# A change to a kernel

A Trainium2 kernel in Tile for eight cores. Each change is traced through the code before it is run; then its result is given, and at the end why.

## The inputs

From the reference program:

~~~python
D_MODEL = 1024
BATCH = 1
SEQ = 256
DEPTH = 2
HEAD_DIM = 64
Q_BLOCK = 128
A_HEADS = 4
A_QK = A_HEADS * 2 * HEAD_DIM
A_V = A_HEADS * 2 * HEAD_DIM
B_HEADS = 8
B_W = B_HEADS * HEAD_DIM
GRID_W = 64
NA_ROWS_MAX = 8
NA_COLS = 16
C_HEADS = 8
C_W = C_HEADS * HEAD_DIM
C_CONFIGS = ((128, 1), (512, 4), (2048, 16))
T5_BUCKETS = 32
T5_MAX_DIST = 1024
T5_HEADS = A_HEADS + C_HEADS
D_FF = 2816
N_BRANCH = 3
IN_SPLITS = [A_QK, A_QK, A_V, B_W, B_W, B_W, C_W, C_W, C_W]
IN_COLS = sum(IN_SPLITS) + N_BRANCH * D_MODEL
EPS = 1e-6
kernel_name = "hybrid_gated_diff_na_dilated_encoder"
_drawn_inputs = setup_float32
def setup_float32(seed: int = 0) -> dict:
    key = jax.random.key(0)
    ks = jax.random.split(key, 26)
    nrm = lambda k, shape, s: jax.random.normal(k, shape, jnp.float32) * s
    gain = lambda k, shape: 1.0 + 0.05 * jax.random.normal(k, shape, jnp.float32)
    D = D_MODEL
    return {
        "x": nrm(ks[0], (BATCH, SEQ, D), 1.0),
        "g_ff1": gain(ks[1], (DEPTH, D)),
        "w1_ff1": nrm(ks[2], (DEPTH, D, D_FF), D ** -0.5),
        "w3_ff1": nrm(ks[3], (DEPTH, D, D_FF), D ** -0.5),
        "w2_ff1": nrm(ks[4], (DEPTH, D_FF, D), D_FF ** -0.5),
        "g_mix": gain(ks[5], (DEPTH, D)),
        "w_in": nrm(ks[6], (DEPTH, D, IN_COLS), D ** -0.5),
        "lam_q1": nrm(ks[7], (DEPTH, HEAD_DIM), 0.1),
        "lam_k1": nrm(ks[8], (DEPTH, HEAD_DIM), 0.1),
        "lam_q2": nrm(ks[9], (DEPTH, HEAD_DIM), 0.1),
        "lam_k2": nrm(ks[10], (DEPTH, HEAD_DIM), 0.1),
        "subln_g": gain(ks[11], (DEPTH, 2 * HEAD_DIM)),
        "na_rpb": nrm(ks[12], (DEPTH, B_HEADS, 2 * NA_ROWS_MAX - 1, 2 * NA_COLS - 1), 0.5),
        "t5_table": nrm(ks[13], (T5_BUCKETS, T5_HEADS), 0.5),
        "w_br_a": nrm(ks[14], (DEPTH, A_V, D), A_V ** -0.5),
        "w_br_b": nrm(ks[15], (DEPTH, B_W, D), B_W ** -0.5),
        "w_br_c": nrm(ks[16], (DEPTH, C_W, D), C_W ** -0.5),
        "w_o": nrm(ks[17], (DEPTH, D, D), D ** -0.5),
        "g_ff2": gain(ks[18], (DEPTH, D)),
        "w1_ff2": nrm(ks[19], (DEPTH, D, D_FF), D ** -0.5),
        "w3_ff2": nrm(ks[20], (DEPTH, D, D_FF), D ** -0.5),
        "w2_ff2": nrm(ks[21], (DEPTH, D_FF, D), D_FF ** -0.5),
        "g_final": gain(ks[22], (D,)),
    }
def setup_float32(seed=0):
    import zlib
    import numpy as np
    out = dict(_drawn_inputs(seed))
    spreads = {}
    factors = {'lam_q2': 5.341}
    for name, (base, spread) in spreads.items():
        noise = np.random.default_rng([zlib.crc32(name.encode()), seed]).standard_normal(out[name].shape)
        drawn = base * np.exp(spread * noise) if base else spread * noise
        out[name] = __import__('jax').numpy.asarray(drawn.astype(out[name].dtype))
    for name, factor in factors.items():
        out[name] = (out[name] * factor).astype(out[name].dtype)
    return out
def setup_inputs():
    return {k: jnp.asarray(v).astype(jnp.bfloat16) for k, v in setup_float32(0).items()}
~~~

## The kernel

This version passes the check below. Parts that the changes do not touch are left out, as marked.

~~~python
import math
from contextlib import ExitStack
import ml_dtypes
import numpy as np
import concourse.bass as bass
from concourse import mybir
BF = mybir.dt.bfloat16
F32 = mybir.dt.float32
I32 = mybir.dt.int32
ALU = mybir.AluOpType
ACT = mybir.ActivationFunctionType
AX = mybir.AxisListType
GROUPS = [list(range(8))]
NEG = -1.0e30
EPS = 1e-6
MAGIC = 1597463007
CORES = ("core_a", "core_b", "hbm")
def input_shard_spec():
    cols = (None, None, CORES)
    rows = (None, CORES, None)
    return {
        "w1_ff1": cols, "w3_ff1": cols, "w2_ff1": rows,
        "w1_ff2": cols, "w3_ff2": cols, "w2_ff2": rows,
        "w_o": rows,
        "g_mix": (None, CORES), "g_ff2": (None, CORES),
    }
def t5_buckets(rel):
    rel = np.asarray(rel)
    n = np.abs(rel)
    nf = np.maximum(n, 1).astype(np.float32)
    large = 8 + (np.log(nf / np.float32(8)) / np.float32(math.log(1024 / 8)) * np.float32(8)).astype(np.int32)
    large = np.minimum(large, 15)
    return np.where(rel > 0, 16, 0) + np.where(n < 8, n, large)
def constants():
    parts, at = [], {}
    def put(name, a):
        full = np.zeros((128, a.shape[1]), np.float32)
        full[: a.shape[0]] = a
        at[name] = (sum(p.shape[1] for p in parts), a.shape[1])
        parts.append(full)
    eye = np.eye(128, dtype=np.float32)
# ... lines 42 to 54 left out
    mult = (np.abs(rel) <= 64) * 1 + (rel % 4 == 0) * 1 + (rel % 16 == 0) * 1
    logc = np.where(mult > 0, np.log(np.maximum(mult, 1)), NEG).astype(np.float32)
    hi = logc.astype(ml_dtypes.bfloat16).astype(np.float32)
    hot = (t5_buckets(rel)[None] == np.arange(32)[:, None]).astype(np.float32)
    hot = np.concatenate([hot, hi[None], (logc - hi)[None]], 0)
    return np.concatenate(parts, 1).astype(ml_dtypes.bfloat16), at, hot.astype(ml_dtypes.bfloat16)
def kernel(tc, ins, outs):
    nc = tc.nc
    out = outs[0]
    V, S, T = nc.vector, nc.scalar, nc.tensor
    table, at, hot_np = constants()
    table_d = nc.inline_tensor(table, name="ctab")
    hot_d = nc.inline_tensor(hot_np, name="chot")
    with ExitStack() as st:
        wp = st.enter_context(tc.sbuf_pool(name="weights", bufs=1))
        ap = st.enter_context(tc.sbuf_pool(name="acts", bufs=1))
        rp = st.enter_context(tc.sbuf_pool(name="rot", bufs=2))
        r1 = st.enter_context(tc.sbuf_pool(name="half", bufs=1))
        pm = st.enter_context(tc.psum_pool(name="pm", bufs=3))
        py = st.enter_context(tc.psum_pool(name="py", bufs=2))
        px = st.enter_context(tc.psum_pool(name="px", bufs=3))
        dp = st.enter_context(tc.tile_pool(name="dram", bufs=1, space=bass.MemoryType.DRAM))
# ... lines 77 to 79 left out
        def bank(pool=pm, tag="mm"):
            return pool.tile([128, 512], F32, name=tag)
        x_nat = [r1.tile([128, 8, 128], BF, name=f"ball{t}")[:].rearrange("p k r -> p (k r)") for t in range(2)]
        grow = ap.tile([1, 1024], BF, name="grow")
        S.dma_start(out=grow[:], in_=ins["g_ff1"][0:1, :])
        for t in range(2):
            nc.sync.dma_start(out=x_nat[t], in_=ins["x"][0, 128 * t:128 * t + 128, :])
        ctab = ap.tile([128, table.shape[1]], BF, name="ctab")
        eye = ap.tile([128, 128], BF, name="eye")
        S.dma_start(out=eye[:], in_=table_d[:, 0:128])
        small = nc.gpsimd.dma_start
        pidp = nc.gpsimd.partition_id()
        hot = ap.tile([34, 512], BF, name="hot")
        S.dma_start(out=hot[:], in_=hot_d[:, :])
        tab2 = ap.tile([34, 2], BF, name="tab2")
        V.memset(tab2[:, 0:1], 0.0)
        V.memset(tab2[:, 1:2], 1.0)
        small(out=tab2[0:32, 0:1], in_=ins["t5_table"][:, bass.ds(pidp // 2, 1)])
        small(out=tab2[0:32, 1:2], in_=ins["t5_table"][:, bass.ds(pidp + 4, 1)])
        def const(name, p=128):
            if name == "eye":
                return eye[0:p, :]
            o, n = at[name]
            return ctab[0:p, o:o + n]
        throttled = []
        def load(dst, src, throttle=True):
            i = nc.sync.dma_start(out=dst, in_=src)
            if throttle and len(throttled) >= 3:
                tc.add_manual_dep(i.ins, throttled[-3].ins.name, mybir.DependencyInfo(mybir.DependencyClass.Sync, mybir.DependencyReason.DATA), reason="few loads in flight")
            throttled.append(i)
            return i
        W, zeroed = {}, []
        def load_ff(name, l, first=False):
            w1 = wp.tile([128, 8, 352], BF, name=f"w1_{name}{l}")
            w3 = wp.tile([128, 8, 352], BF, name=f"w3_{name}{l}")
            w2 = wp.tile([128, 3, 1024], BF, name=f"w2_{name}{l}")
            s1 = ins[f"w1_{name}"][l].rearrange("(k p) f -> p k f", p=128)
            s3 = ins[f"w3_{name}"][l].rearrange("(k p) f -> p k f", p=128)
            for q in range(2):
                ks = slice(4 * q, 4 * q + 4)
                load(w1[:, ks, :], s1[:, ks, :], not first)
                load(w3[:, ks, :], s3[:, ks, :], not first)
            s2 = ins[f"w2_{name}"][l]
            load(w2[:, 0:2, :], s2[0:256, :].rearrange("(c p) d -> p c d", p=128), not first)
            load(w2[0:96, 2, :], s2[256:352, :], not first)
            W[name, l] = (w1, w3, w2)
        def load_mix(l):
            w = wp.tile([128, 8, 1152], BF, name=f"win{l}")
            src = ins["w_in"][l].rearrange("(k p) c -> p k c", p=128)
            wv = w[:, :, 0:768].rearrange("p k (t c) -> p k t c", t=3)
            ha = pid // 2
            for t in (1, 0, 2):
                load(wv[:, :, t, 0:128], src[:, :, bass.ds(ha * 128 + 512 * t, 128)])
                load(wv[:, :, t, 128:192], src[:, :, bass.ds(pid * 64 + 1536 + 512 * t, 64)])
                load(wv[:, :, t, 192:256], src[:, :, bass.ds(pid * 64 + 3072 + 512 * t, 64)])
            for n in range(3):
                load(w[:, :, 768 + 128 * n:896 + 128 * n], src[:, :, bass.ds(pid * 128 + 4608 + 1024 * n, 128)])
            wa = wp.tile([128, 4, 128], BF, name=f"wa{l}")
            wb = wp.tile([128, 8, 128], BF, name=f"wb{l}")
            zeroed.append(wb[64:128, :, :])
            load(wb[0:64, :, :], ins["w_br_b"][l, :, bass.ds(pid * 128, 128)].rearrange("(h p) d -> p h d", p=64))
            wc = wp.tile([128, 8, 128], BF, name=f"wc{l}")
            zeroed.append(wc[0:64, :, :])
            load(wc[64:128, :, :], ins["w_br_c"][l, :, bass.ds(pid * 128, 128)].rearrange("(h p) d -> p h d", p=64))
            load(wa[:], ins["w_br_a"][l, :, bass.ds(pid * 128, 128)].rearrange("(h p) d -> p h d", p=128))
            wo = wp.tile([128, 1024], BF, name=f"wo{l}")
            load(wo[:], ins["w_o"][l])
            W["mix", l] = (w, wa, wb, wc, wo)
        load_ff("ff1", 0, first=True)
        fhl = ap.tile([2, 2, 512], BF, name="fhl")
        fd = dp.tile([4, 512], BF, name="fd")
        x_own = ap.tile([128, 2, 128], BF, name="x_own")
        gown = ap.tile([128, 8], BF, name="gown")
        lam_in = ap.tile([128, 2, 4, 64], BF, name="lam_in")
        bias_b = ap.tile([128, 2, 2, 4, 64], BF, name="bias_b")
        bias_a = ap.tile([64, 2, 256], BF, name="bias_a")
        bias_c = ap.tile([128, 2, 2, 256], BF, name="bias_c")
        gfin = ap.tile([128, 128], BF, name="gfin")
        GI = {("mix", 0): 0, ("mix", 1): 1, ("ff2", 0): 2, ("ff2", 1): 3, ("ff1", 1): 4}
        def small_loads():
            small(out=gown[:, 0:2], in_=ins["g_mix"][:, :].rearrange("l p -> p l"))
            small(out=gown[:, 4:5], in_=ins["g_ff1"][1, bass.ds(pidp * 128, 128)].unsqueeze(1))
            small(out=x_own[:], in_=ins["x"][0, :, bass.ds(pidp * 128, 128)].rearrange("(t p) d -> p t d", p=128))
            small(out=gown[:, 2:4], in_=ins["g_ff2"][:, :].rearrange("l p -> p l"))
            small(out=gown[:, 5:7], in_=ins["subln_g"][:, :].rearrange("l p -> p l"))
            small(out=ctab[:], in_=table_d[:, :])
            small(out=fd[:].rearrange("(a b) f -> a b f", a=2), in_=fhl[:])
            src = fd[0:1, bass.ds((1 - pidp % 2) * 64, 256)]
            small(out=bias_a[:], in_=bass.AP(tensor=src.tensor, offset=src.offset, ap=[[1, 64], [128, 2], [1, 256]]))
            fda = fd[:]
            for b in range(2):
                small(out=bias_c[:, :, b, :], in_=bass.AP(tensor=fda.tensor, offset=fda.offset + (2 + b) * 512, ap=[[1, 128], [128, 2], [1, 256]]))
            rpb = ins["na_rpb"]
            for half in range(2):
                for P in range(2):
                    src = rpb[0].flatten()[bass.ds(pidp * 465 + (6 - 2 * half + P) * 31 - 48, 1)]
                    for l in range(2):
                        small(out=bias_b[64 * P:64 * P + 64, l, half, :, :], in_=bass.AP(tensor=src.tensor, offset=src.offset + 3720 * l, ap=[[1, 64], [31, 4], [1, 64]]))
            for i, nm in enumerate(("lam_q1", "lam_k1", "lam_q2", "lam_k2")):
                small(out=lam_in[:, :, i, :], in_=ins[nm][:, :].partition_broadcast(128))
            gf = ins["g_final"]
            small(out=gfin[:], in_=bass.AP(tensor=gf[:].tensor, offset=gf[:].offset, ap=[[0, 16], [128, 8], [1, 128]]))
        ones = ap.tile([128, 128], BF, name="ones")
        V.memset(ones[:], 1.0)
        def rsqrt_cols(v, rows=128):
            y = rp.tile([128, 1], F32, name="rs_y")[0:rows]
            t = rp.tile([128, 1], F32, name="rs_t")[0:rows]
            V.tensor_scalar(y.bitcast(I32), v.bitcast(I32), -0.5, float(MAGIC), op0=ALU.mult, op1=ALU.add)
            for i in range(2):
                V.tensor_scalar(t, y, v, y, op0=ALU.mult, op1=ALU.mult)
                V.tensor_scalar(t, t, -0.5, 1.5, op0=ALU.mult, op1=ALU.add)
                if i == 0:
                    V.tensor_tensor(y, t, y, op=ALU.mult)
            return y, t
        def mean_eps(total, n):
            v = rp.tile([128, 1], F32, name="rs_v")
            V.tensor_scalar(v[:], total, 1.0 / n, EPS, op0=ALU.mult, op1=ALU.add)
            return v[:]
        class Norm:
            pass
        def row_scales(nm, v, column=False):
            y, t = rsqrt_cols(v)
            dg = rp.tile([128, 128], BF, name="diag")
            V.tensor_scalar(dg[:], const("eye"), y, t, op0=ALU.mult, op1=ALU.mult)
            bp = bank(px, "x")
            T.matmul(bp[:, 0:128], ones[:], dg[:], start=True, stop=True)
            bc = rp.tile([128, 128], F32, name="bc")
            S.copy(bc[:], bp[:, 0:128])
            nm.bc = bc
            if column:
                nm.rs = rp.tile([128, 1], F32, name="rs")
                V.tensor_tensor(nm.rs[:], y, t, op=ALU.mult)
        N = [Norm(), Norm()]
        gb = [bank(py, "y"), bank(py, "y")]
        for q in range(2):
            T.matmul(gb[q][:], ones[0:1, :], grow[:, 512 * q:512 * q + 512], start=True, stop=True)
        for t in range(2):
            h = rp.tile([128, 8, 128], BF, name=f"xall{t}")
            xg0 = rp.tile([128, 8, 128], BF, name=f"ya{t}")[:].rearrange("p k r -> p (k r)")
            for q in range(2):
                V.tensor_tensor(xg0[:, 512 * q:512 * q + 512], x_nat[t][:, 512 * q:512 * q + 512], gb[q][:], op=ALU.mult)
                b = bank()
                for k in range(4):
                    T.matmul(b[:, 128 * k:128 * k + 128], xg0[:, 512 * q + 128 * k:512 * q + 128 * k + 128], const("eye"), start=k == 0, stop=k == 3)
                S.copy(h[:, 4 * q:4 * q + 4, :].rearrange("p k r -> p (k r)"), b[:])
            N[t].x = h
            if t == 0:
                fps = bank(px, "x")
                T.matmul(fps[0:2, :], tab2[:], hot[:], start=True, stop=True)
                V.tensor_copy(fhl[:, 0, :], fps[0:2, :])
                V.tensor_tensor(fhl[:, 1, :], fps[0:2, :], fhl[:, 0, :], op=ALU.subtract)
                small_loads()
        for t in range(2):
            ssq = rp.tile([128, 1], F32, name="ssq")
            junk = r1.tile([128, 8, 128], BF, name=f"y{t}")[:].rearrange("p k r -> p (k r)")
            S.activation(junk, x_nat[t], ACT.Square, accum_out=ssq[:])
            N[t].ssq = ssq
        load_mix(0)
        load_ff("ff2", 0)
        load_ff("ff1", 1)
        load_mix(1)
        load_ff("ff2", 1)
        xres = [ap.tile([128, 128], F32, name=f"xres{t}") for t in range(2)]
        gvec = ap.tile([128, 8], F32, name="gvec")
        gscale = ap.tile([128, 8], F32, name="gscale")
        def own_residual():
            V.tensor_copy(gvec[:, 0:7], gown[:, 0:7])
            b = bank(px, "x")
            for t in range(2):
                T.matmul(b[:, 128 * t:128 * t + 128], x_own[:, t, :], const("eye"), start=t == 0, stop=t == 1)
            for t in range(2):
                V.tensor_copy(xres[t][:], b[:, 128 * t:128 * t + 128])
        coef = ap.tile([128, 2], F32, name="coef")
        gsub = ap.tile([128, 2], F32, name="gsub")
        def tables():
            bb = bias_b[:].rearrange("p l h r k -> p (l h r) k")
            V.tensor_tensor(bb, bb, const("keep").unsqueeze(1).to_broadcast([128, 16, 64]), op=ALU.mult)
            V.tensor_tensor(bb, bb, const("drop").unsqueeze(1).to_broadcast([128, 16, 64]), op=ALU.add)
            V.tensor_scalar(sel[:, bass.ds(pidv * 128, 128)], const("eye"), 4.0, None, op0=ALU.mult)
            for l in range(2):
                lam_init = 0.8 - 0.6 * math.exp(-0.3 * l)
                pr = ap.tile([128, 2, 64], F32, name=f"lampr{l}")
                sm = ap.tile([128, 4], F32, name=f"lamsm{l}")
                V.tensor_tensor(pr[:], lam_in[:, l, 0:4:2, :], lam_in[:, l, 1:4:2, :], op=ALU.mult)
                V.reduce_sum(sm[:, 0:2], pr[:], axis=AX.X)
                S.activation(sm[:, 2:4], sm[:, 0:2], ACT.Exp)
                V.memset(coef[:, l:l + 1], 1.0)
                V.tensor_scalar(coef[64:128, l:l + 1], sm[64:128, 3:4], sm[64:128, 2:3], -lam_init, op0=ALU.subtract, op1=ALU.add)
                V.tensor_scalar(gsub[:, l:l + 1], gvec[:, 5 + l:6 + l], 1.0 - lam_init, None, op0=ALU.mult)
        class Exchange:
            def __init__(self, scale, gcol):
                self.scale, self.gcol = scale, gcol
                self.ya = [rp.tile([128, 8, 128], BF, name=f"ya{t}") for t in range(2)]
                self.xall = [rp.tile([128, 8, 128], BF, name=f"xall{t}") for t in range(2)]
                self.sall = [rp.tile([128, 8, 1], F32, name=f"sall{t}") for t in range(2)]
                outs = [z[:] for t in range(2) for z in (self.ya[t], self.xall[t], self.sall[t])]
                self.ctx = tc.collective(replica_groups=GROUPS, shared_outs=outs, sems=6)
                self.cc = self.ctx.__enter__()
            def send(self, t, y):
                cc = self.cc
                inc = cc.remote_dma_broadcast_einops(self.ya[t][:], y[:], remote_sem=cc.sems[t], rearrange="R p S f -> S p R f")
                cc.wait_inc(cc.sems[t], inc, acquire=[self.ya[t][:]])
            def sum(self, t):
                cc = self.cc
                b = bank(px, "x")
                for r in range(8):
                    T.matmul(b[:, 0:128], const("eye"), self.ya[t][:, r, :], start=r == 0, stop=r == 7)
                V.scalar_tensor_tensor(xres[t][:], b[:, 0:128], self.scale, xres[t][:], op0=ALU.mult, op1=ALU.add)
                xg = r1.tile([128, 128], BF, name=f"xg{t}")
                V.tensor_scalar(xg[:], xres[t][:], gvec[:, self.gcol:self.gcol + 1], None, op0=ALU.mult)
                sq = r1.tile([128, 128], BF, name=f"sq{t}")
                S.activation(sq[:], xres[t][:], ACT.Square)
                inc = cc.remote_dma_broadcast_einops(self.xall[t][:], xg[:], remote_sem=cc.sems[2 + t], repeat="R p f -> S p R f")
                cc.wait_inc(cc.sems[2 + t], inc, acquire=[self.xall[t][:]])
                N[t] = Norm()
                N[t].x, N[t].sq = self.xall[t], sq
            def stat(self, t):
                cc = self.cc
                sp = bank(px, "x")
                T.matmul(sp[:, 0:1], N[t].sq[:], ones[:, 0:1], start=True, stop=True)
                ss = r1.tile([128, 1], F32, name=f"ss{t}")
                V.tensor_copy(ss[:], sp[:, 0:1])
                inc = cc.remote_dma_broadcast_einops(self.sall[t][:], ss[:], remote_sem=cc.sems[4 + t], repeat="R p f -> S p R f")
                cc.wait_inc(cc.sems[4 + t], inc, acquire=[self.sall[t][:]])
            def close(self):
                self.ctx.__exit__(None, None, None)
            def scales(self, t, column=False):
                j = rp.tile([128, 8], F32, name="rs_j")
                v = rp.tile([128, 1], F32, name="rs_v")
                V.tensor_scalar(j[:], self.sall[t][:, :, 0], 1.0 / 1024, EPS / 8, op0=ALU.mult, op1=ALU.add, accum_out=v[:])
                row_scales(N[t], v[:], column)
        FC = (128, 128, 96)
        def ff(name, l, t, hooks={}, last=False, kparts=1):
            run = lambda k: [f() for f in hooks.get(k, ())]
            w1, w3, w2 = W[name, l]
            h = N[t].x
            bs = [bank() for c in range(3)]
            gs = []
            def up(c, j, k0, k1):
                n = FC[c]
                for k in range(k0, k1):
                    T.matmul(bs[c][0:n, 128 * j:128 * j + 128], (w1, w3)[j][:, k, 128 * c:128 * c + n], h[:, k, :], start=(k == 0 and j == 0), stop=(k == 7 and j == 1))
            def act(c):
                n = FC[c]
                s = rp.tile([128, 2, 128], BF, name="s")
                V.tensor_tensor(s[0:n], bs[c][0:n, 0:256].rearrange("p (a r) -> p a r", a=2), N[t].bc[0:n].unsqueeze(1).to_broadcast([n, 2, 128]), op=ALU.mult)
                th = rp.tile([128, 128], F32, name="th")
                S.activation(th[0:n], s[0:n, 0, :], ACT.Tanh, scale=0.5)
                u = rp.tile([128, 128], BF, name="u")
                V.tensor_tensor(u[0:n], s[0:n, 0, :], s[0:n, 1, :], op=ALU.mult)
                g = rp.tile([128, 128], BF, name=f"g{c}")
                V.scalar_tensor_tensor(g[0:n], th[0:n], 1.0, u[0:n], op0=ALU.add, op1=ALU.mult)
                gs.append(g)
            if kparts > 1:
                for c in range(3):
                    for j in range(2):
                        up(c, j, 0, 4)
            k0 = 0 if kparts == 1 else 4
            ys = [bank(py, "y"), bank(py, "y")]
            if last:
                xb = rp.tile([128, 128], BF, name="xb")
                V.tensor_copy(xb[:], xres[t][:])
                for q in range(2):
                    T.matmul(ys[q][:], xb[:], sel[:, 512 * q:512 * q + 512], start=True, stop=False)
            for j in range(2):
                up(0, j, k0, 8)
            run("up0")
            for j in range(2):
                up(1, j, k0, 8)
            run("up1")
            act(0)
            up(2, 0, k0, 8)
            run("mid")
            act(1)
            up(2, 1, k0, 8)
            run("up2")
            act(2)
            if not last:
                for c in range(3):
                    for j in range(8):
                        T.matmul(ys[j // 4][:, 128 * (j % 4):128 * (j % 4) + 128], w2[0:FC[c], c, 128 * j:128 * j + 128], gs[c][0:FC[c], :], start=(c == 0 and j % 4 == 0), stop=(c == 2 and j % 4 == 3))
            else:
                for c in range(3):
                    for q in range(2):
                        T.matmul(ys[q][:], gs[c][0:FC[c], :], w2[0:FC[c], c, 512 * q:512 * q + 512], start=False, stop=c == 2)
            run("down")
            return evac_y(ys, t)
        def evac_y(ys, t):
            y = r1.tile([128, 8, 128], BF, name=f"y{t}")
            S.copy(y[:, 0:4, :].rearrange("p k r -> p (k r)"), ys[0][:])
            V.tensor_copy(y[:, 4:8, :].rearrange("p k r -> p (k r)"), ys[1][:])
            return y
        qa = ap.tile([128, 2, 128], BF, name="qa")
        qb = ap.tile([128, 2, 128], BF, name="qb")
        qc = ap.tile([128, 2, 128], BF, name="qc")
        vt = ap.tile([128, 2, 384], BF, name="vt")
        kt = ap.tile([128, 2, 256], BF, name="kt")
        sel = ap.tile([128, 1024], BF, name="sel")
        for z in zeroed[0:2] + [qa[:], qb[:], qc[:], vt[:]] + zeroed[2:4] + [sel[:]]:
            nc.gpsimd.memset(z, 0.0)
        def qkv(l, t, hooks):
            w = W["mix", l][0]
            h = N[t].x
            b = bank()
            order = (256, 384, 0, 128)
            for i, c0 in enumerate(order):
                for k in range(8):
                    T.matmul(b[:, c0:c0 + 128], w[:, k, c0:c0 + 128], h[:, k, :], start=(i == 0 and k == 0), stop=(i == 3 and k == 7))
            hooks[0]()
            bv = bank()
            for k in range(8):
                T.matmul(bv[:, 0:256], h[:, k, :], w[:, k, 512:768], start=k == 0, stop=k == 7)
            hooks[1]()
            bc, rs = N[t].bc, N[t].rs
            V.tensor_tensor(kt[:, :, 128 * t:128 * t + 128], b[:, 256:512].rearrange("p (a r) -> p a r", a=2), bc[:].unsqueeze(1).to_broadcast([128, 2, 128]), op=ALU.mult)
            par = pidv % 2
            for m in range(2):
                ps = slice(64 * m, 64 * m + 64)
                V.scalar_tensor_tensor(qa[ps, t, 64 * m:64 * m + 64], b[ps, bass.ds(par * 64, 64)], 0.125, bc[ps, bass.ds(par * 64, 64)], op0=ALU.mult, op1=ALU.mult)
            V.scalar_tensor_tensor(qb[0:64, t, :], b[0:64, 128:256], 0.125, bc[0:64], op0=ALU.mult, op1=ALU.mult)
            V.scalar_tensor_tensor(qc[64:128, t, :], b[64:128, 128:256], 0.125, bc[64:128], op0=ALU.mult, op1=ALU.mult)
            S.activation(vt[:, t, 0:192], bv[:, 0:192], ACT.Copy, scale=rs[:, 0:1])
            S.activation(vt[:, t, 320:384], bv[:, 192:256], ACT.Copy, scale=rs[:, 0:1])
        def gates(l, t):
            w = W["mix", l][0]
            h = N[t].x
            b = bank()
            for n in range(3):
                for k in range(8):
                    T.matmul(b[:, 128 * n:128 * n + 128], w[:, k, 768 + 128 * n:896 + 128 * n], h[:, k, :], start=(n == 0 and k == 0), stop=(n == 2 and k == 7))
            return b
        def gates_act(t, b):
            z = r1.tile([128, 3, 128], BF, name=f"z{t}")
            V.tensor_tensor(z[:], b[:, 0:384].rearrange("p (n r) -> p n r", n=3), N[t].bc[:].unsqueeze(1).to_broadcast([128, 3, 128]), op=ALU.mult)
            tg = r1.tile([128, 384], F32, name=f"tg{t}")
            S.activation(tg[:], z[:].rearrange("p n r -> p (n r)"), ACT.Tanh, scale=0.5)
            return tg
        def scores_a(l, t):
            b = bank()
            T.matmul(b[:, 0:256], const("flip2", 64), bias_a[:, 1 - t, :], start=True, stop=False)
            T.matmul(b[:, 0:256], qa[:, t, :], kt[:, 0, :], start=False, stop=True)
            return b
        def scores_bc(l, t):
            b = bank(py, "y")
            T.matmul(b[:, 0:256], const("flip"), bias_b[:, l, t, :, :].rearrange("p r k -> p (r k)"), start=True, stop=False)
            T.matmul(b[:, 256:512], const("flip"), bias_c[:, 1 - t, 0, :], start=False, stop=False)
            T.matmul(b[:, 256:512], const("flip"), bias_c[:, 1 - t, 1, :], start=False, stop=False)
            T.matmul(b[:, 0:256], qb[:, t, :], kt[:, 1, :], start=False, stop=False)
            T.matmul(b[:, 256:512], qc[:, t, :], kt[:, 1, :], start=False, stop=True)
            return b
        def row_max(b, n, name):
            mx = rp.tile([128, 2], F32, name="mx" + name)
            V.reduce_max(mx[:, 0:n], b[:, 0:256 * n].rearrange("p (a k) -> p a k", a=n), axis=AX.X)
            nm = rp.tile([128, 2], F32, name="nm" + name)
            V.tensor_scalar(nm[:, 0:n], mx[:, 0:n], -1.0, None, op0=ALU.mult)
            return nm
        def exps(b, nm, n, name):
            p = rp.tile([128, n, 256], BF, name="p" + name)
            den = rp.tile([128, 2], F32, name="den" + name)
            for i in range(n):
                S.activation(p[:, i, :], b[:, 256 * i:256 * i + 256], ACT.Exp, bias=nm[:, i:i + 1], scale=1.0, accum_out=den[:, i:i + 1])
            return p, den
        def inverse(den, n, name):
            rd = rp.tile([128, 2], F32, name="rd" + name)
            V.reciprocal(rd[:, 0:n], den[:, 0:n])
            return rd
        def turn_a(l, p, den):
            rd = inverse(den, 1, "a")
            da = rp.tile([128, 64], BF, name="da")
            V.tensor_scalar(da[:], const("eye2"), rd[:, 0:1], coef[:, l:l + 1], op0=ALU.mult, op1=ALU.mult)
            b = bank()
            for kh in range(2):
                T.matmul(b[:, 64 * kh:64 * kh + 64], p[:, 0, 128 * kh:128 * kh + 128], da[:], start=kh == 0, stop=kh == 1)
            return b
        def turn_bc(p, den):
            rd = inverse(den, 2, "b")
            db = rp.tile([128, 2, 128], BF, name="db")
            for i in range(2):
                V.tensor_scalar(db[:, i, :], const("eye"), rd[:, i:i + 1], None, op0=ALU.mult)
# ... lines 459 to 462 left out
            sb = rp.tile([128, 512], BF, name="sb")
            S.copy(sb[:], pt[:])
            return sb
        def values_bc(t, sb):
            ob = bank(px, "x")
            for kh in range(2):
                for i in range(2):
                    T.matmul(ob[:, 0:128], vt[:, kh, 128 + 128 * i:256 + 128 * i], sb[:, 256 * kh + 128 * i:256 * kh + 128 * i + 128], start=(kh == 0 and i == 0), stop=(kh == 1 and i == 1))
            o = r1.tile([128, 128], BF, name=f"obc{t}")
            S.copy(o[:], ob[:, 0:128])
            return o
        def values_a(turned):
            sa = rp.tile([128, 2, 2, 64], BF, name="sa")
# ... lines 476 to 480 left out
            on = rp.tile([128, 128], BF, name="on")
            sq = rp.tile([128, 128], BF, name="sqa")
            ss = rp.tile([128, 1], F32, name="ssa")
# ... lines 484 to 486 left out
        def norm_a(l, on, ss):
            y, t = rsqrt_cols(mean_eps(ss[:], 128))
            dg = rp.tile([128, 128], BF, name="dga")
            V.tensor_scalar(dg[:], const("eye"), y, t, op0=ALU.mult, op1=ALU.mult)
            bt = bank(px, "x")
            T.matmul(bt[:, 0:128], on[:], dg[:], start=True, stop=True)
            o = r1.tile([128, 128], BF, name="oa")
            V.tensor_scalar(o[:], bt[:, 0:128], gsub[:, l:l + 1], None, op0=ALU.mult)
            return o
        def merge(l, t, oa, obc, tg):
            _, wa, wb, wc, wo = W["mix", l]
            b = bank()
            for i, w in enumerate((wb, wc)):
                for h in range(8):
                    T.matmul(b[:, 128 + 128 * i:256 + 128 * i], w[:, h, :], obc[:, h, :], start=(i == 0 and h == 0), stop=False)
            yield
            for h in range(4):
                T.matmul(b[:, 0:128], wa[:, h, :], oa[:, 2 * h:2 * h + 2, 64 * t:64 * t + 64], start=False, stop=h == 3)
            gm = rp.tile([128, 384], F32, name="gm")
            V.scalar_tensor_tensor(gm[:], tg[:], 1.0, b[:, 0:384], op0=ALU.add, op1=ALU.mult)
            m1 = rp.tile([128, 128], F32, name="m1")
            m = rp.tile([128, 128], BF, name="m")
            V.tensor_tensor(m1[:], gm[:, 0:128], gm[:, 128:256], op=ALU.add)
            V.tensor_tensor(m[:], m1[:], gm[:, 256:384], op=ALU.add)
            yield
            ys = [bank(py, "y"), bank(py, "y")]
            for j in range(8):
                T.matmul(ys[j // 4][:, 128 * (j % 4):128 * (j % 4) + 128], wo[:, 128 * j:128 * j + 128], m[:], start=j % 4 == 0, stop=j % 4 == 3)
            yield evac_y(ys, t)
        def ff_stage(name, l, pend, gcol, summed=False):
            if pend:
                hooks = {"up1": [lambda: pend.scales(0)]}
                if not summed:
                    hooks["up1"].append(lambda: pend.sum(1))
                    hooks["mid"] = [lambda: pend.stat(1)]
            else:
                hooks = {"up1": [lambda: row_scales(N[0], mean_eps(N[0].ssq[:], 1024))]}
            y = ff(name, l, 0, hooks, kparts=1 if pend else 2)
            if pend:
                pend.close()
            X = Exchange(0.25, gcol)
            X.send(0, y)
            hooks = {"up0": [lambda: pend.scales(1)] if pend else [lambda: row_scales(N[1], mean_eps(N[1].ssq[:], 1024)), own_residual], "up1": [lambda: X.sum(0)], "mid": [lambda: X.stat(0)]}
            y = ff(name, l, 1, hooks)
            X.send(1, y)
            return X
        def mix_stage(l, X):
            qkv(l, 0, (lambda: X.sum(1), lambda: (X.scales(0, True), X.stat(1), X.close())))
            g0 = gates(l, 0)
            tg = [gates_act(0, g0)]
            qkv(l, 1, (lambda: X.scales(1, True), lambda: None))
            sa = [scores_a(l, t) for t in range(2)]
            sb = [scores_bc(l, t) for t in range(2)]
            na = [row_max(sa[t], 1, "a") for t in range(2)]
            nb = [row_max(sb[t], 2, "b") for t in range(2)]
            pa = [exps(sa[t], na[t], 1, "a") for t in range(2)]
            pb = [exps(sb[t], nb[t], 2, "b") for t in range(2)]
            g1 = gates(l, 1)
            ta = [turn_a(l, *pa[t]) for t in range(2)]
            on, ss = values_a(ta)
            sb0 = turn_bc(*pb[0])
            sb1 = turn_bc(*pb[1])
            oa = norm_a(l, on, ss)
            ob = [values_bc(0, sb0), values_bc(1, sb1)]
            tg.append(gates_act(1, g1))
            oall = r1.tile([128, 8, 128], BF, name="oall")
            ball = [r1.tile([128, 8, 128], BF, name=f"ball{t}") for t in range(2)]
            with tc.collective(replica_groups=GROUPS, shared_outs=[oall[:], ball[0][:], ball[1][:]], sems=3) as cc:
                for i, (dst, src) in enumerate(((ball[0], ob[0]), (ball[1], ob[1]), (oall, oa))):
                    inc = cc.remote_dma_broadcast_einops(dst[:], src[:], remote_sem=cc.sems[i], repeat="R p f -> S p R f")
                    cc.wait_inc(cc.sems[i], inc, acquire=[dst[:]])
            X = Exchange(0.5, GI["ff2", l])
            ms = [merge(l, t, oall, ball[t], tg[t]) for t in range(2)]
            for i in range(2):
                for m in ms:
                    next(m)
            for t in range(2):
                X.send(t, next(ms[t]))
            for t in range(2):
                X.sum(t)
            for t in range(2):
                X.stat(t)
            return X
        X = ff_stage("ff1", 0, None, GI["mix", 0])
        tables()
        X = mix_stage(0, X)
        X = ff_stage("ff2", 0, X, GI["ff1", 1], summed=True)
        X = ff_stage("ff1", 1, X, GI["mix", 1])
        X = mix_stage(1, X)
        fya = [rp.tile([128, 8, 128], BF, name=f"ya{t}") for t in range(2)]
        fall = [rp.tile([128, 8, 128], BF, name=f"xall{t}") for t in range(2)]
        X.close()
        ysend = [ff("ff2", 1, 0, {"up1": [lambda: X.scales(0)]}, last=True)]
        with tc.collective(replica_groups=GROUPS, shared_outs=[z[:] for z in fya + fall], sems=4) as cc:
            def send(t):
                inc = cc.remote_dma_broadcast_einops(fya[t][:], ysend[t][:], remote_sem=cc.sems[t], rearrange="R (S p) c f -> S (p c) R f")
                cc.wait_inc(cc.sems[t], inc, acquire=[fya[t][:]])
            def finish(t):
                b = bank(px, "x")
                for r in range(8):
                    T.matmul(b[:, 0:128], const("eye"), fya[t][:, r, :], start=r == 0, stop=r == 7)
                fq = rp.tile([128, 128], BF, name="fq")
                fs = rp.tile([128, 1], F32, name="fs")
                S.activation(fq[:], b[:, 0:128], ACT.Square, scale=0.25, accum_out=fs[:])
                fsb = rp.tile([128, 1], BF, name="fsb")
                V.tensor_copy(fsb[:], fs[:])
                fr = rp.tile([128, 1], BF, name="fr")
                V.tensor_tensor(fr[:], fs[:], fsb[:], op=ALU.subtract)
                sp = bank(px, "x")
                T.matmul(sp[:, 0:1], const("blk"), fsb[:], start=True, stop=False)
                T.matmul(sp[:, 0:1], const("blk"), fr[:], start=False, stop=True)
                xf = rp.tile([128, 128], F32, name="xf")
                V.scalar_tensor_tensor(xf[:], b[:, 0:128], 0.25, gfin[:], op0=ALU.mult, op1=ALU.mult)
                y, r = rsqrt_cols(mean_eps(sp[:, 0:1], 1024))
                fo = rp.tile([128, 128], BF, name="fo")
                V.tensor_scalar(fo[:], xf[:], y, r, op0=ALU.mult, op1=ALU.mult)
                inc = cc.remote_dma_broadcast_einops(fall[t][:], fo[:], remote_sem=cc.sems[2 + t], repeat="R p f -> S p R f")
                cc.wait_inc(cc.sems[2 + t], inc, acquire=[fall[t][:]])
            send(0)
            ysend.append(ff("ff2", 1, 1, {"up0": [lambda: X.scales(1)], "up1": [lambda: finish(0)]}, last=True))
            send(1)
            finish(1)
        for t in range(2):
            dst = out[0, 128 * t:128 * t + 128, :].rearrange("(r p) (c f) -> (p c) r f", r=8, c=8)
            nc.sync.dma_start(out=dst, in_=fall[t][:])
~~~

## The check

Each version is built for the chip and then run in the instruction-level simulator with its race detector on. The run must end, and the outputs must be finite and agree with the reference within bounds. A version can fail by a data race, a semaphore race, a deadlock, NaN or inf, wrong values, a read of memory that it has not written, or a refusal by the build. The simulator fills memory that was never written with NaN and refuses most reads of bytes that still belong to an earlier tile. Tile gives a tile its slot at its first write; tiles of one tag take their slots in the order in which the code first writes them, while other ready work may be reordered; a deadlock over slots is found when the kernel is built.

## Change 1, to the kernel above

~~~diff
--- before.py
+++ after.py
@@ -108,7 +108,21 @@
                 tc.add_manual_dep(i.ins, throttled[-3].ins.name, mybir.DependencyInfo(mybir.DependencyClass.Sync, mybir.DependencyReason.DATA), reason="few loads in flight")
             throttled.append(i)
             return i
-        W, zeroed = {}, []
+        W = {}
+        qa = ap.tile([128, 2, 128], BF, name="qa")
+        qb = ap.tile([128, 2, 128], BF, name="qb")
+        qc = ap.tile([128, 2, 128], BF, name="qc")
+        vt = ap.tile([128, 2, 384], BF, name="vt")
+        kt = ap.tile([128, 2, 256], BF, name="kt")
+        sel = ap.tile([128, 1024], BF, name="sel")
+        wbc = [[wp.tile([128, 8, 128], BF, name=f"{z}{l}") for z in ("wb", "wc")] for l in range(2)]
+        ones = ap.tile([128, 128], BF, name="ones")
+        V.memset(ones[:], 1.0)
+        for z in (qa[:], qb[:], qc[:], vt[:], sel[:]):
+            V.memset(z, 0.0)
+        for l in range(2):
+            V.memset(wbc[l][0][64:128, :, :], 0.0)
+            V.memset(wbc[l][1][0:64, :, :], 0.0)
         def load_ff(name, l, first=False):
             w1 = wp.tile([128, 8, 352], BF, name=f"w1_{name}{l}")
             w3 = wp.tile([128, 8, 352], BF, name=f"w3_{name}{l}")
@@ -132,14 +146,13 @@
                 load(wv[:, :, t, 0:128], src[:, :, bass.ds(ha * 128 + 512 * t, 128)])
                 load(wv[:, :, t, 128:192], src[:, :, bass.ds(pid * 64 + 1536 + 512 * t, 64)])
                 load(wv[:, :, t, 192:256], src[:, :, bass.ds(pid * 64 + 3072 + 512 * t, 64)])
+            if l == 0:
+                bias_loads()
             for n in range(3):
                 load(w[:, :, 768 + 128 * n:896 + 128 * n], src[:, :, bass.ds(pid * 128 + 4608 + 1024 * n, 128)])
             wa = wp.tile([128, 4, 128], BF, name=f"wa{l}")
-            wb = wp.tile([128, 8, 128], BF, name=f"wb{l}")
-            zeroed.append(wb[64:128, :, :])
+            wb, wc = wbc[l]
             load(wb[0:64, :, :], ins["w_br_b"][l, :, bass.ds(pid * 128, 128)].rearrange("(h p) d -> p h d", p=64))
-            wc = wp.tile([128, 8, 128], BF, name=f"wc{l}")
-            zeroed.append(wc[0:64, :, :])
             load(wc[64:128, :, :], ins["w_br_c"][l, :, bass.ds(pid * 128, 128)].rearrange("(h p) d -> p h d", p=64))
             load(wa[:], ins["w_br_a"][l, :, bass.ds(pid * 128, 128)].rearrange("(h p) d -> p h d", p=128))
             wo = wp.tile([128, 1024], BF, name=f"wo{l}")
@@ -156,31 +169,34 @@
         bias_c = ap.tile([128, 2, 2, 256], BF, name="bias_c")
         gfin = ap.tile([128, 128], BF, name="gfin")
         GI = {("mix", 0): 0, ("mix", 1): 1, ("ff2", 0): 2, ("ff2", 1): 3, ("ff1", 1): 4}
-        def small_loads():
-            small(out=gown[:, 0:2], in_=ins["g_mix"][:, :].rearrange("l p -> p l"))
+        def own_loads():
             small(out=gown[:, 4:5], in_=ins["g_ff1"][1, bass.ds(pidp * 128, 128)].unsqueeze(1))
             small(out=x_own[:], in_=ins["x"][0, :, bass.ds(pidp * 128, 128)].rearrange("(t p) d -> p t d", p=128))
-            small(out=gown[:, 2:4], in_=ins["g_ff2"][:, :].rearrange("l p -> p l"))
-            small(out=gown[:, 5:7], in_=ins["subln_g"][:, :].rearrange("l p -> p l"))
-            small(out=ctab[:], in_=table_d[:, :])
-            small(out=fd[:].rearrange("(a b) f -> a b f", a=2), in_=fhl[:])
-            src = fd[0:1, bass.ds((1 - pidp % 2) * 64, 256)]
-            small(out=bias_a[:], in_=bass.AP(tensor=src.tensor, offset=src.offset, ap=[[1, 64], [128, 2], [1, 256]]))
-            fda = fd[:]
-            for b in range(2):
-                small(out=bias_c[:, :, b, :], in_=bass.AP(tensor=fda.tensor, offset=fda.offset + (2 + b) * 512, ap=[[1, 128], [128, 2], [1, 256]]))
             rpb = ins["na_rpb"]
             for half in range(2):
                 for P in range(2):
                     src = rpb[0].flatten()[bass.ds(pidp * 465 + (6 - 2 * half + P) * 31 - 48, 1)]
                     for l in range(2):
                         small(out=bias_b[64 * P:64 * P + 64, l, half, :, :], in_=bass.AP(tensor=src.tensor, offset=src.offset + 3720 * l, ap=[[1, 64], [31, 4], [1, 64]]))
+        def gain_loads():
+            q = nc.sync.dma_start
+            q(out=gown[:, 0:2], in_=ins["g_mix"][:, :].rearrange("l p -> p l"))
+            q(out=gown[:, 2:4], in_=ins["g_ff2"][:, :].rearrange("l p -> p l"))
+            q(out=gown[:, 5:7], in_=ins["subln_g"][:, :].rearrange("l p -> p l"))
+            q(out=fd[:].rearrange("(a b) f -> a b f", a=2), in_=fhl[:])
+            src = fd[0:1, bass.ds((1 - pidp % 2) * 64, 256)]
+            small(out=bias_a[:], in_=bass.AP(tensor=src.tensor, offset=src.offset, ap=[[1, 64], [128, 2], [1, 256]]))
+        def bias_loads():
+            nc.sync.dma_start(out=ctab[:], in_=table_d[:, :])
+            fda = fd[:]
+            for b in range(2):
+                nc.sync.dma_start(out=bias_c[:, :, b, :], in_=bass.AP(tensor=fda.tensor, offset=fda.offset + (2 + b) * 512, ap=[[1, 128], [128, 2], [1, 256]]))
+        def lambda_loads():
             for i, nm in enumerate(("lam_q1", "lam_k1", "lam_q2", "lam_k2")):
-                small(out=lam_in[:, :, i, :], in_=ins[nm][:, :].partition_broadcast(128))
+                nc.sync.dma_start(out=lam_in[:, :, i, :], in_=ins[nm][:, :].partition_broadcast(128))
+        def final_loads():
             gf = ins["g_final"]
-            small(out=gfin[:], in_=bass.AP(tensor=gf[:].tensor, offset=gf[:].offset, ap=[[0, 16], [128, 8], [1, 128]]))
-        ones = ap.tile([128, 128], BF, name="ones")
-        V.memset(ones[:], 1.0)
+            nc.sync.dma_start(out=gfin[:], in_=bass.AP(tensor=gf[:].tensor, offset=gf[:].offset, ap=[[0, 16], [128, 8], [1, 128]]))
         def rsqrt_cols(v, rows=128):
             y = rp.tile([128, 1], F32, name="rs_y")[0:rows]
             t = rp.tile([128, 1], F32, name="rs_t")[0:rows]
@@ -197,48 +213,50 @@
             return v[:]
         class Norm:
             pass
-        def row_scales(nm, v, column=False):
-            y, t = rsqrt_cols(v)
-            dg = rp.tile([128, 128], BF, name="diag")
-            V.tensor_scalar(dg[:], const("eye"), y, t, op0=ALU.mult, op1=ALU.mult)
-            bp = bank(px, "x")
-            T.matmul(bp[:, 0:128], ones[:], dg[:], start=True, stop=True)
-            bc = rp.tile([128, 128], F32, name="bc")
-            S.copy(bc[:], bp[:, 0:128])
-            nm.bc = bc
+        def newton(nm, column=False):
+            y, t = rsqrt_cols(nm.v)
+            nm.dg = rp.tile([128, 128], BF, name="diag")
+            V.tensor_scalar(nm.dg[:], const("eye"), y, t, op0=ALU.mult, op1=ALU.mult)
             if column:
                 nm.rs = rp.tile([128, 1], F32, name="rs")
                 V.tensor_tensor(nm.rs[:], y, t, op=ALU.mult)
+        def spread(nm):
+            bp = bank(px, "x")
+            T.matmul(bp[:, 0:128], ones[:], nm.dg[:], start=True, stop=True)
+            nm.bc = rp.tile([128, 128], F32, name="bc")
+            S.copy(nm.bc[:], bp[:, 0:128])
         N = [Norm(), Norm()]
         gb = [bank(py, "y"), bank(py, "y")]
         for q in range(2):
             T.matmul(gb[q][:], ones[0:1, :], grow[:, 512 * q:512 * q + 512], start=True, stop=True)
-        for t in range(2):
+        def first(t):
             h = rp.tile([128, 8, 128], BF, name=f"xall{t}")
             xg0 = rp.tile([128, 8, 128], BF, name=f"ya{t}")[:].rearrange("p k r -> p (k r)")
             for q in range(2):
                 V.tensor_tensor(xg0[:, 512 * q:512 * q + 512], x_nat[t][:, 512 * q:512 * q + 512], gb[q][:], op=ALU.mult)
-                b = bank()
+                b = bank(px, "x")
                 for k in range(4):
                     T.matmul(b[:, 128 * k:128 * k + 128], xg0[:, 512 * q + 128 * k:512 * q + 128 * k + 128], const("eye"), start=k == 0, stop=k == 3)
                 S.copy(h[:, 4 * q:4 * q + 4, :].rearrange("p k r -> p (k r)"), b[:])
             N[t].x = h
-            if t == 0:
-                fps = bank(px, "x")
-                T.matmul(fps[0:2, :], tab2[:], hot[:], start=True, stop=True)
-                V.tensor_copy(fhl[:, 0, :], fps[0:2, :])
-                V.tensor_tensor(fhl[:, 1, :], fps[0:2, :], fhl[:, 0, :], op=ALU.subtract)
-                small_loads()
-        for t in range(2):
             ssq = rp.tile([128, 1], F32, name="ssq")
             junk = r1.tile([128, 8, 128], BF, name=f"y{t}")[:].rearrange("p k r -> p (k r)")
             S.activation(junk, x_nat[t], ACT.Square, accum_out=ssq[:])
-            N[t].ssq = ssq
+            N[t].v = mean_eps(ssq[:], 1024)
+        own_loads()
+        first(0)
+        fps = bank(px, "x")
+        T.matmul(fps[0:2, :], tab2[:], hot[:], start=True, stop=True)
+        V.tensor_copy(fhl[:, 0, :], fps[0:2, :])
+        V.tensor_tensor(fhl[:, 1, :], fps[0:2, :], fhl[:, 0, :], op=ALU.subtract)
+        gain_loads()
         load_mix(0)
+        lambda_loads()
         load_ff("ff2", 0)
         load_ff("ff1", 1)
         load_mix(1)
         load_ff("ff2", 1)
+        final_loads()
         xres = [ap.tile([128, 128], F32, name=f"xres{t}") for t in range(2)]
         gvec = ap.tile([128, 8], F32, name="gvec")
         gscale = ap.tile([128, 8], F32, name="gscale")
@@ -307,7 +325,8 @@
                 j = rp.tile([128, 8], F32, name="rs_j")
                 v = rp.tile([128, 1], F32, name="rs_v")
                 V.tensor_scalar(j[:], self.sall[t][:, :, 0], 1.0 / 1024, EPS / 8, op0=ALU.mult, op1=ALU.add, accum_out=v[:])
-                row_scales(N[t], v[:], column)
+                N[t].v = v[:]
+                newton(N[t], column)
         FC = (128, 128, 96)
         def ff(name, l, t, hooks={}, last=False, kparts=1):
             run = lambda k: [f() for f in hooks.get(k, ())]
@@ -327,6 +346,8 @@
                 S.activation(th[0:n], s[0:n, 0, :], ACT.Tanh, scale=0.5)
                 u = rp.tile([128, 128], BF, name="u")
                 V.tensor_tensor(u[0:n], s[0:n, 0, :], s[0:n, 1, :], op=ALU.mult)
+                return n, th, u
+            def gate(c, n, th, u):
                 g = rp.tile([128, 128], BF, name=f"g{c}")
                 V.scalar_tensor_tensor(g[0:n], th[0:n], 1.0, u[0:n], op0=ALU.add, op1=ALU.mult)
                 gs.append(g)
@@ -334,6 +355,7 @@
                 for c in range(3):
                     for j in range(2):
                         up(c, j, 0, 4)
+                run("part")
             k0 = 0 if kparts == 1 else 4
             ys = [bank(py, "y"), bank(py, "y")]
             if last:
@@ -347,13 +369,16 @@
             for j in range(2):
                 up(1, j, k0, 8)
             run("up1")
-            act(0)
+            a0 = act(0)
             up(2, 0, k0, 8)
             run("mid")
-            act(1)
+            a1 = act(1)
+            gate(0, *a0)
             up(2, 1, k0, 8)
             run("up2")
-            act(2)
+            a2 = act(2)
+            gate(1, *a1)
+            gate(2, *a2)
             if not last:
                 for c in range(3):
                     for j in range(8):
@@ -369,14 +394,6 @@
             S.copy(y[:, 0:4, :].rearrange("p k r -> p (k r)"), ys[0][:])
             V.tensor_copy(y[:, 4:8, :].rearrange("p k r -> p (k r)"), ys[1][:])
             return y
-        qa = ap.tile([128, 2, 128], BF, name="qa")
-        qb = ap.tile([128, 2, 128], BF, name="qb")
-        qc = ap.tile([128, 2, 128], BF, name="qc")
-        vt = ap.tile([128, 2, 384], BF, name="vt")
-        kt = ap.tile([128, 2, 256], BF, name="kt")
-        sel = ap.tile([128, 1024], BF, name="sel")
-        for z in zeroed[0:2] + [qa[:], qb[:], qc[:], vt[:]] + zeroed[2:4] + [sel[:]]:
-            nc.gpsimd.memset(z, 0.0)
         def qkv(l, t, hooks):
             w = W["mix", l][0]
             h = N[t].x
@@ -513,28 +530,30 @@
             for j in range(8):
                 T.matmul(ys[j // 4][:, 128 * (j % 4):128 * (j % 4) + 128], wo[:, 128 * j:128 * j + 128], m[:], start=j % 4 == 0, stop=j % 4 == 3)
             yield evac_y(ys, t)
-        def ff_stage(name, l, pend, gcol, summed=False):
-            if pend:
-                hooks = {"up1": [lambda: pend.scales(0)]}
-                if not summed:
-                    hooks["up1"].append(lambda: pend.sum(1))
-                    hooks["mid"] = [lambda: pend.stat(1)]
+        def ff_stage(name, l, pend, gcol, nxt, summed=False):
+            if pend is None:
+                hooks = {"part": [lambda: (first(1), newton(N[0]))], "up1": [lambda: spread(N[0])], "down": [lambda: newton(N[1])]}
+            elif summed:
+                hooks = {"up0": [lambda: spread(N[0])]}
             else:
-                hooks = {"up1": [lambda: row_scales(N[0], mean_eps(N[0].ssq[:], 1024))]}
+                hooks = {"up0": [lambda: spread(N[0])], "up1": [lambda: pend.sum(1)], "mid": [lambda: pend.stat(1)], "down": [lambda: pend.scales(1)]}
             y = ff(name, l, 0, hooks, kparts=1 if pend else 2)
             if pend:
                 pend.close()
             X = Exchange(0.25, gcol)
             X.send(0, y)
-            hooks = {"up0": [lambda: pend.scales(1)] if pend else [lambda: row_scales(N[1], mean_eps(N[1].ssq[:], 1024)), own_residual], "up1": [lambda: X.sum(0)], "mid": [lambda: X.stat(0)]}
+            hooks = {"up0": [lambda: spread(N[1])], "up1": [lambda: X.sum(0)], "mid": [lambda: X.stat(0)], "down": [lambda: X.scales(0, nxt)]}
+            if pend is None:
+                hooks["up0"].append(own_residual)
             y = ff(name, l, 1, hooks)
             X.send(1, y)
             return X
         def mix_stage(l, X):
-            qkv(l, 0, (lambda: X.sum(1), lambda: (X.scales(0, True), X.stat(1), X.close())))
+            qkv(l, 0, (lambda: (X.sum(1), spread(N[0])), lambda: (X.stat(1), X.close())))
             g0 = gates(l, 0)
+            X.scales(1, True)
             tg = [gates_act(0, g0)]
-            qkv(l, 1, (lambda: X.scales(1, True), lambda: None))
+            qkv(l, 1, (lambda: spread(N[1]), lambda: None))
             sa = [scores_a(l, t) for t in range(2)]
             sb = [scores_bc(l, t) for t in range(2)]
             na = [row_max(sa[t], 1, "a") for t in range(2)]
@@ -566,17 +585,19 @@
                 X.sum(t)
             for t in range(2):
                 X.stat(t)
+            for t in range(2):
+                X.scales(t)
             return X
-        X = ff_stage("ff1", 0, None, GI["mix", 0])
+        X = ff_stage("ff1", 0, None, GI["mix", 0], True)
         tables()
         X = mix_stage(0, X)
-        X = ff_stage("ff2", 0, X, GI["ff1", 1], summed=True)
-        X = ff_stage("ff1", 1, X, GI["mix", 1])
+        X = ff_stage("ff2", 0, X, GI["ff1", 1], False, summed=True)
+        X = ff_stage("ff1", 1, X, GI["mix", 1], True)
         X = mix_stage(1, X)
         fya = [rp.tile([128, 8, 128], BF, name=f"ya{t}") for t in range(2)]
         fall = [rp.tile([128, 8, 128], BF, name=f"xall{t}") for t in range(2)]
         X.close()
-        ysend = [ff("ff2", 1, 0, {"up1": [lambda: X.scales(0)]}, last=True)]
+        ysend = [ff("ff2", 1, 0, {"up0": [lambda: spread(N[0])]}, last=True)]
         with tc.collective(replica_groups=GROUPS, shared_outs=[z[:] for z in fya + fall], sems=4) as cc:
             def send(t):
                 inc = cc.remote_dma_broadcast_einops(fya[t][:], ysend[t][:], remote_sem=cc.sems[t], rearrange="R (S p) c f -> S (p c) R f")
@@ -603,7 +624,7 @@
                 inc = cc.remote_dma_broadcast_einops(fall[t][:], fo[:], remote_sem=cc.sems[2 + t], repeat="R p f -> S p R f")
                 cc.wait_inc(cc.sems[2 + t], inc, acquire=[fall[t][:]])
             send(0)
-            ysend.append(ff("ff2", 1, 1, {"up0": [lambda: X.scales(1)], "up1": [lambda: finish(0)]}, last=True))
+            ysend.append(ff("ff2", 1, 1, {"up0": [lambda: spread(N[1])], "up1": [lambda: finish(0)]}, last=True))
             send(1)
             finish(1)
         for t in range(2):
~~~

### Trace

1. The diff in order, facts only.
 - (a) `qa`, `qb`, `qc`, `vt`, `kt`, `sel`, `ones` and the four `wb`/`wc` tiles are made early. Zeroing moves from `nc.gpsimd.memset` to `V.memset`, and the `zeroed` list goes.
 - (b) `load_mix` takes `wb, wc = wbc[l]` and calls `bias_loads()` when `l == 0`.
 - (c) `small_loads` splits into `own_loads`, `gain_loads`, `bias_loads`, `lambda_loads` and `final_loads`. Several DMAs move from the gpsimd queue to sync.
 - (d) `row_scales` splits into `newton` (tags `rs_y`, `rs_t`, `diag`, `rs`) and `spread` (a `px` bank, tag `bc`).
 - (e) The prologue loop becomes `first(t)`, with transposes in `px` instead of `pm`. `first(1)` moves into the "part" hook.
 - (f) `Exchange.scales` stores `N[t].v` and calls `newton` only.
 - (g) `ff` splits `act` into `act` and `gate`, and gains the "part" hook.
 - (h) `ff_stage`, `mix_stage` and the tail re-place `spread` and `scales`.

2. Zeroed tiles. `V.memset(wbc[l][0][64:128, :, :], 0.0)` covers partitions 64-127 of `wb`, and `load(wb[0:64, :, :], ...)` covers 0-63. `wc` is the reverse: memset on 0-63, load on 64-127. All 128 rows that `merge` reads through `w[:, h, :]` are therefore written. `qa`, `qb`, `qc`, `vt` and `sel` are zeroed before `qkv` and `tables` write parts of them. `kt` has no memset, but `qkv` fills columns 0-127 at t=0 and 128-255 at t=1 before `scores_a`. The names, shapes and pools are the same as before, so the space is unchanged. VectorE may write SBUF, and the start partitions are 0 and 64.

3. Is each small load still complete before its reader? `gvec[:, 0:7]` is copied from `gown[:, 0:7]`. Columns 0-1, 2-3 and 5-6 come from `gain_loads`, and column 4 from `own_loads`. Both calls precede `own_residual`, which runs in `ff_stage`. `x_own` and `bias_b` are in `own_loads`. `lam_in` is loaded before `tables()`, and `gfin` before `finish`.
 `ctab` is now loaded in `bias_loads`. The earlier uses of `const("eye")` return the separate `eye` tile. The first reader of `ctab` in the printed code is `const("keep")` in `tables()`, after `load_mix(0)`.

4. `fd` crosses queues: sync writes it from `fhl`, gpsimd reads it into `bias_a`, and sync reads it into `bias_c`. The Trainium skill states that two DMAs are not ordered by sharing a queue and that a completion semaphore is needed. Is one there? `fd` is a tile of pool `dp`, and the reads name `src.tensor` and `fda.tensor` of that tile, traced after the write. Tile generates the waits for such a read-after-write. `fhl` is written by both `V` lines before `gain_loads()`.
 Register scope: `src = fd[0:1, bass.ds((1 - pidp % 2) * 64, 256)]` is still issued by `small`, the gpsimd queue that owns `pidp`. Every DMA moved to sync has a static address. The line that defines `pid` is left out, but its use is unchanged.

5. Are the moved DMAs legal on sync? None casts, since BF goes to BF, and none accumulates; those are the features the Trainium skill ties to gpsimd. `gown` columns move 2-byte runs, 256 per DMA, and `bias_c` 256 rows, far below 65,535 per engine. `gfin` reads `[[0, 16], [128, 8], [1, 128]]` into [128,128]. That is the same element count, with a repeated source only, which is allowed. The differing dim split was accepted from gpsimd, and the Trainium skill names no restriction that would reject it from SP.

6. Can the sync queue lock? The `fd` write waits for `fhl`, then `fps`, then `tab2` and `hot`, which are loaded on gpsimd and scalar. `first(0)` needs `x_nat`, `grow` and `eye`, all issued earlier. Nothing upstream waits for a later sync DMA. `load` throttles only against `throttled[-3]`, an earlier load. No cycle appears.

7. Prologue PSUM. `gb` holds both `py` slots. `first(1)` in "part" reads `gb` last, and `ys = [bank(py, "y"), ...]` comes after `run("part")`, so the slots are free by then. The `bs` banks hold all three `pm` slots after the half-k pass. `first` draws from `px` (3 slots): two banks at t=0, `fps`, two at t=1, then `spread`, each evacuated by a following S or V line. A `pm` draw at this point would have blocked; the diff uses `px`.
 The k 0-3 matmuls leave groups open in `bs` while `first(1)` issues `start=k == 0`. Those starts clear only their own `px` banks.

8. Other prologue tags. `ya1` and `xall1` are first written by `first(1)`, before `Exchange` makes its own, so the two slots rotate as before. `junk` (`y0`, `y1`) precedes `evac_y` of the same t, and `x_nat[1]` is last read in `first(1)`, well before `ball1` in `mix_stage`. `N[1].x` and `N[1].v` exist before the second `ff`.

9. Values that now live longer in two-slot tags.
 - `rs_v`: `first(0)` takes slot 0, `first(1)` slot 1. `newton(N[0])` reads slot 0 in "part" and `newton(N[1])` reads slot 1 in "down" of t=0. The next writer is `X.scales(0)` in "down" of t=1. No third writer intervenes.
 - `diag`: N0, N1, then `X.scales(0)`. N0's was consumed by `spread` in "up1". Then `X.scales(1)` after `gates`, with N1's consumed in "up0" of t=1. At the end of `mix_stage` two are live, and both are consumed by the next stage's "up0" hooks before the next `scales`.
 - `bc`: one per `spread`, two per stage. The mix's first one replaces the t=0 one, finished before the second `ff` ended.

10. Does every `spread` find a `dg`, and every act a `bc`? First stage: `newton(N[0])` in "part", `spread` in "up1", then `act(0)`. N1: "down", then "up0". `mix_stage(0)`: `X.scales(0, True)` in "down", `spread(N[0])` in `hooks[0]`, then `bc, rs = N[t].bc, N[t].rs` after both hooks. `rs` exists because `nxt` is True. N1: `X.sum(1)` in hook 0 makes a new `Norm`, stat in hook 1, `X.scales(1, True)` after `gates`, and spread in the next `qkv`.
 `ff2` 0: both scales are done at the end of mix. Its own `scales(0, False)` feeds `ff1` 1, which uses no `rs`. `ff1` 1: `sum(1)`, `stat(1)`, `scales(1)` run in "up1", "mid", "down", then `spread(N[1])` in "up0". It passes True to mix 1. The tail: both scales done in mix 1. Replacing `N[0]` in `X.sum(0)` during the t=1 `ff` leaves `act` on `N[1]`.

11. `act`/`gate` slots: `th` and `u` have two slots. The order is act 0, act 1, gate 0, act 2, gate 1, gate 2. The third `th` needs the first released, and `gate(0, *a0)` is issued before `act(2)`. `gs` ends in order 0, 1, 2 before the down matmuls. This closes.

12. Could the early `scales` make cores wait in a ring? `X.scales(0)` in "down" puts a wait for `sall[0]` ahead of the V half of `evac_y` for t=1. A peer's `stat(0)` needs `ya[0]` from `send(0)` and its own `sum(0)`, none of which needs `send(1)`. `pend.scales(1)` in "down" of t=0 waits on peers' `stat(1)`, which needs the previous stage's `send(1)`, not the new `send(0)`. Each `wait_inc` keeps its semaphore of the six and its count; no send was added or removed. `close` still follows the last stat of its exchange.

13. Weighing. No printed line leaves a buffer unwritten, a slot unreleased or a semaphore changed. The riskiest new accesses are `first(1)` reading `gb` inside `ff`, closed by `ys` being taken only after `run("part")`, and the cross-queue `fd` reads, closed by the DRAM tile's tracked dependency. The arithmetic is the same, only moved. The forecast is a pass, with residual doubt about the sync-issued `gfin` shape.

Verdict before the run: it passes the check (chance of passing: 87 in 100).

### Result

The version passed the check.

## Why change 1 passed

A near version produced NaN or inf:

~~~text
concourse.bass_interp.WorkerFailure: Worker process crashed during simulation: 1 (exit code 1), 2 (exit code 1), 3 (exit code 1), 4 (exit code 1), 5 (exit code 1), 6 (exit code 1), 7 (exit code 1), 8 (exit code 1)
Worker 1 raised bass_rust.NonfiniteError: fd_172 has 32768 nan elements, 100%
(The other workers' errors are in this exception's `raised`, and on stderr.)
~~~

From that version to this one:

~~~diff
--- before.py
+++ after.py
@@ -179,6 +179,4 @@
                     for l in range(2):
                         small(out=bias_b[64 * P:64 * P + 64, l, half, :, :], in_=bass.AP(tensor=src.tensor, offset=src.offset + 3720 * l, ap=[[1, 64], [31, 4], [1, 64]]))
-            src = fd[0:1, bass.ds((1 - pidp % 2) * 64, 256)]
-            small(out=bias_a[:], in_=bass.AP(tensor=src.tensor, offset=src.offset, ap=[[1, 64], [128, 2], [1, 256]]))
         def gain_loads():
             q = nc.sync.dma_start
@@ -187,4 +185,6 @@
             q(out=gown[:, 5:7], in_=ins["subln_g"][:, :].rearrange("l p -> p l"))
             q(out=fd[:].rearrange("(a b) f -> a b f", a=2), in_=fhl[:])
+            src = fd[0:1, bass.ds((1 - pidp % 2) * 64, 256)]
+            small(out=bias_a[:], in_=bass.AP(tensor=src.tensor, offset=src.offset, ap=[[1, 64], [128, 2], [1, 256]]))
         def bias_loads():
             nc.sync.dma_start(out=ctab[:], in_=table_d[:, :])
~~~

The easiest place to break was `fd`, a DRAM scratch tile that must be filled from `fhl` before the bias loads read it. The change splits the old `small_loads`, which held the write and the reads in one sequence, over several functions called at different points.

The version keeps `q(out=fd[:].rearrange("(a b) f -> a b f", a=2), in_=fhl[:])` ahead of `src = fd[0:1, ...]` and the `bias_a` load inside `gain_loads`. `gain_loads()` follows both writes of `fhl`, and `bias_loads()` comes later, inside `load_mix(0)`. Tile derives a read-after-write dependency from the order in which accesses are traced, so the wait spans the sync write and the gpsimd read. The Trainium skill on DMA says a shared queue would not order such a pair; a completion wait is needed.

The near version put the `bias_a` read in `own_loads()`, called before `first(0)` and so before any write of `fd`. No earlier write existed to wait for. Its message names `fd_172` with 32768 NaN elements, 100%. The read pattern `[[1, 64], [128, 2], [1, 256]]` covers 64 × 2 × 256 = 32768 elements, although `fd` holds 2048, so the message fits exactly that load. The rule comes from the code order and from the simulator's NaN fill.

On a chip. No chip run of this version is shown, and a pass in the simulator leaves that open.

The trace in hindsight. Step 4 decided it: it asked whether a completion wait stands between the `fd` write and its reads, and closed on the reads being "traced after the write", which is the order the near version lacked. Step 13 named the same access among the riskiest. The pass settles, for build and simulator only, step 13's doubt about the sync-issued `gfin` shape. It also agrees with steps 7 and 9 on the `px` draws and the two-slot tags. Step 4 noted that the line defining `pid` is left out; nothing rested on it.

To carry over. When a group of small loads is split into functions called at different points, check for each scratch DRAM tile that its write is still traced before every read, since Tile can only wait for a write it has already seen.
